# A change to a kernel

A Trainium2 kernel in Tile. Each change is traced through the code before it is run; then its result is given, and at the end why.

## The inputs

From the reference program:

~~~python
D_MODEL = 1024
BATCH = 1
SEQ = 256
DEPTH = 2
MIX_WIDTH = D_MODEL
GM_HEADS = 4
GM_WIDTH = MIX_WIDTH // 2
GM_HEAD_DIM = GM_WIDTH // GM_HEADS
GM_CHUNK = 128
GLA_HEADS = 4
GLA_WIDTH = MIX_WIDTH - GM_WIDTH
GLA_DV = GLA_WIDTH // GLA_HEADS
GLA_KEY_WIDTH = GLA_WIDTH // 2
GLA_DK = GLA_KEY_WIDTH // GLA_HEADS
GLA_GATE_RANK = 16
GLA_TAU = 16.0
GLA_CHUNK = 64
IN_COLS = 2 * GM_WIDTH + 2 * GLA_KEY_WIDTH + 2 * GLA_WIDTH + GLA_GATE_RANK
D_FF = 2816
N_EXPERTS = 8
TOP_K = 2
D_FF_EXPERT = 3584
N_DENSE = (DEPTH + 1) // 2
N_MOE = DEPTH // 2
LN_EPS = 1e-5
RMS_EPS = 1e-6
DEEPNORM_ALPHA = (2 * DEPTH) ** 0.25
DEEPNORM_BETA = (8 * DEPTH) ** -0.25
kernel_name = 'hybrid_gmlp_gla_deepnorm_moe'
_drawn_inputs = setup_inputs
def setup_inputs(seed: int = 0) -> dict:
    key = jax.random.key(seed)
    ks = jax.random.split(key, 22)
    nrm = jax.random.normal
    f32 = jnp.float32
    D = D_MODEL
    return {
        'x': nrm(ks[0], (BATCH, SEQ, D), f32),
        'w_in': nrm(ks[1], (DEPTH, D, IN_COLS), f32) * D ** -0.5,
        'gm_ws': nrm(ks[2], (DEPTH, GM_HEADS, GM_CHUNK, GM_CHUNK), f32) * GM_CHUNK ** -0.5,
        'gm_bs': 1.0 + 0.1 * nrm(ks[3], (DEPTH, GM_HEADS, GM_CHUNK), f32),
        'gm_ln_g': 1.0 + 0.1 * nrm(ks[4], (DEPTH, GM_WIDTH), f32),
        'gm_ln_b': 0.02 * nrm(ks[5], (DEPTH, GM_WIDTH), f32),
        'gla_wa2': nrm(ks[6], (DEPTH, GLA_GATE_RANK, GLA_KEY_WIDTH), f32) * GLA_GATE_RANK ** -0.5,
        'gla_ba': 0.1 * nrm(ks[7], (DEPTH, GLA_KEY_WIDTH), f32),
        'gla_norm_g': 1.0 + 0.1 * nrm(ks[8], (DEPTH, GLA_WIDTH), f32),
        'w_out': nrm(ks[9], (DEPTH, MIX_WIDTH, D), f32) * MIX_WIDTH ** -0.5 * DEEPNORM_BETA,
        'ln_mix_g': 1.0 + 0.1 * nrm(ks[10], (DEPTH, D), f32),
        'ln_mix_b': 0.02 * nrm(ks[11], (DEPTH, D), f32),
        'ffn_w_gate': nrm(ks[12], (N_DENSE, D, D_FF), f32) * D ** -0.5,
        'ffn_w_up': nrm(ks[13], (N_DENSE, D, D_FF), f32) * D ** -0.5,
        'ffn_w_down': nrm(ks[14], (N_DENSE, D_FF, D), f32) * D_FF ** -0.5 * DEEPNORM_BETA,
        'router_w': nrm(ks[15], (N_MOE, D, N_EXPERTS), f32) * D ** -0.5,
        'exp_w_gate': nrm(ks[16], (N_MOE, N_EXPERTS, D, D_FF_EXPERT), f32) * D ** -0.5,
        'exp_w_up': nrm(ks[17], (N_MOE, N_EXPERTS, D, D_FF_EXPERT), f32) * D ** -0.5,
        'exp_w_down': nrm(ks[18], (N_MOE, N_EXPERTS, D_FF_EXPERT, D), f32) * D_FF_EXPERT ** -0.5 * DEEPNORM_BETA,
        'ln_ffn_g': 1.0 + 0.1 * nrm(ks[19], (DEPTH, D), f32),
        'ln_ffn_b': 0.02 * nrm(ks[20], (DEPTH, D), f32),
    }
def setup_inputs(seed=0):
    import zlib
    import numpy as np
    out = dict(_drawn_inputs(seed))
    spreads = {}
    factors = {'gm_ln_b': 8.0, 'gla_ba': 5.099}
    for name, (base, spread) in spreads.items():
        noise = np.random.default_rng([zlib.crc32(name.encode()), seed]).standard_normal(out[name].shape)
        drawn = base * np.exp(spread * noise) if base else spread * noise
        out[name] = __import__('jax').numpy.asarray(drawn.astype(out[name].dtype))
    for name, factor in factors.items():
        out[name] = (out[name] * factor).astype(out[name].dtype)
    return out
~~~

## The kernel

This version passes the check below.

~~~python
from contextlib import ExitStack
import concourse.bass as bass
import concourse.tile as tile
from concourse import mybir
from concourse.masks import make_identity
from concourse._compat import with_exitstack
F32 = mybir.dt.float32
F32R = mybir.dt.float32r
I32 = mybir.dt.int32
AF = mybir.ActivationFunctionType
ALU = mybir.AluOpType
AX = mybir.AxisListType
P = 128
D = 1024
KT = D // P
DEPTH = 2
H = 4
FF = 2816
FE = 3584
NE = 8
ALPHA = float((2 * DEPTH) ** 0.25)
LN_EPS = 1e-5
RMS_EPS = 1e-6
TAU = 16.0
NS = 16
NX = 2
NR = 6
NC = 3
NQ = 5
NB2 = 10
NB1 = 7
NBT = 15
LEAD = 18
LEAD_E = 8
@with_exitstack
def trunk(ctx: ExitStack, tc: tile.TileContext, x, w_in, gm_ws, gm_bs, gm_ln_g, gm_ln_b, gla_wa2, gla_ba,
          gla_norm_g, w_out, ln_mix_g, ln_mix_b, ffn_g, ffn_u, ffn_d, router_w, exp_g, exp_u, exp_d,
          ln_ffn_g, ln_ffn_b, out):
    nc = tc.nc
    x = x[0]
    out = out[0]
    const = ctx.enter_context(tc.tile_pool(name="const", bufs=1))
    wt = ctx.enter_context(tc.tile_pool(name="wt", bufs=1))
    act = ctx.enter_context(tc.tile_pool(name="act", bufs=2))
    mix_only = ctx.enter_context(ExitStack())
    mix = mix_only.enter_context(tc.tile_pool(name="mix", bufs=1))
    ps_y = ctx.enter_context(tc.tile_pool(name="psy", bufs=4, space=bass.MemoryType.PSUM))
    ps_w = ctx.enter_context(tc.tile_pool(name="psw", bufs=4, space=bass.MemoryType.PSUM))
    def f4(name, dt=F32, shape=(P, D)):
        return act.tile(list(shape), dt, tag="f4", name=name, bufs=2)
    def s2(name, dt=F32, shape=(P, 512)):
        return act.tile(list(shape), dt, tag="s2", name=name, bufs=NB2)
    def s1(name, dt=F32, shape=(P, 256)):
        return mix.tile(list(shape), dt, tag="s1", name=name, bufs=NB1)
    def tiny(name, n, dt=F32):
        return act.tile([P, n], dt, tag="tiny", name=name, bufs=NBT, padded_shape=[P, 32])
    def psy(name, shape=(P, 512), dt=F32):
        return ps_y.tile(list(shape), dt, tag="y", name=name)
    def psw(name, shape=(P, 512), dt=F32):
        return ps_w.tile(list(shape), dt, tag="w", name=name)
    ctx.enter_context(tc.manual_schedule())
    xf = [f4(f"xin{tb}") for tb in range(2)]
    nc.sync.dma_start(xf[0], x[0:P, :])
    warm = const.tile([P, 1], F32, name="warm")
    nc.vector.memset(warm, 0.0)
    nc.scalar.activation(warm, warm, AF.Gelu)
    ident = const.tile([P, P], F32, name="ident")
    make_identity(nc, ident)
    tri = s2("tri")[:, 0:P]
    nc.gpsimd.memset(tri, 1.0 / TAU)
    nc.gpsimd.affine_select(tri, tri, pattern=[[1, P]], compare_op=ALU.is_ge, fill=0.0, base=0,
                            channel_multiplier=-1)
    nc.gpsimd.memset(tri[0:64, 64:128], 0.0)
    suf = s2("suf")[:, 0:P]
    nc.gpsimd.memset(suf, 1.0 / TAU)
    nc.gpsimd.affine_select(suf, suf, pattern=[[-1, P]], compare_op=ALU.is_ge, fill=0.0, base=-1,
                            channel_multiplier=1)
    nc.gpsimd.memset(suf[64:128, 0:64], 0.0)
    cmask = const.tile([P, 2], F32, name="cmask")
    nc.gpsimd.memset(cmask, 0.0)
    nc.gpsimd.memset(cmask[0:64, 0:1], 1.0)
    nc.gpsimd.memset(cmask[64:128, 1:2], 1.0)
    tri_r = mix.tile([P, P], F32R, name="tri_r")
    nc.vector.tensor_copy(tri_r, tri)
    suf_r = mix.tile([P, P], F32R, name="suf_r")
    nc.vector.tensor_copy(suf_r, suf)
    cind_r = const.tile([P, 2], F32R, name="cind_r")
    nc.vector.tensor_scalar(cind_r, cmask, 1.0 / TAU, None, op0=ALU.mult)
    mask_i = tri_r.bitcast(I32)
    mhalf = const.tile([P, 4], F32, name="mhalf")
    nc.gpsimd.memset(mhalf, -0.5)
    qbd = []
    scT = []
    for tb in range(2):
        t = mix.tile([P, 2, 2, P], F32, name=f"qbd{tb}")
        nc.gpsimd.memset(t, 0.0)
        qbd.append(t)
        t = mix.tile([P, H, P], F32, name=f"scT{tb}")
        nc.gpsimd.memset(t, 0.0)
        scT.append(t)
    idle = list(range(NS))
    room = [wt] * NS
    class Stream:
        def __init__(self):
            self.plan, self.index, self.parts, self.raw, self.held = [], {}, {}, {}, {}
            self.loaded = self.split = self.freed = 0
            self.hold = False
            self.now = self.at = 0
            self.lead, self.reserve = LEAD, NR
        def add(self, key, src, a, b, pieces=1, ticks=4):
            self.index[key] = len(self.plan)
            self.plan.append((src, a, b, pieces, self.at))
            self.at += ticks
        def cols(self, key, w, c0, n, pieces=(1, 1), ticks=None):
            v = w[:, c0:c0 + n].rearrange("(k p) n -> p k n", p=P)
            kk = 2048 // n
            for u in range(KT // kk):
                self.add((*key, u), v[:, u * kk:u * kk + kk, :], kk, n, pieces[u], ticks or kk)
        def rows(self, key, w, r0, ticks=4):
            self.add(key, w[r0:r0 + 256, :].rearrange("(k p) n -> p k n", p=P), 2, D, 1, ticks)
        def slot(self, name, dt, a, b):
            n = idle.pop(0)
            t = room[n].tile([P, 2048], dt, tag=f"w{n}", name=name)
            return t[:, 0:a * b].rearrange("p (a b) -> p a b", a=a), n
        def load(self):
            i = self.loaded
            src, a, b, pieces, _ = self.plan[i]
            self.raw[i] = r, _ = self.slot(f"r{i}", F32, a, b)
            n = a // pieces
            for q in range(0, a, n):
                nc.sync.dma_start(r[:, q:q + n, :], src[:, q:q + n, :])
            self.loaded += 1
        def convert(self):
            for _ in self.converting():
                pass
        def converting(self):
            i = self.split
            src, a, b, pieces, _ = self.plan[i]
            if i == self.loaded:
                self.load()
            r, slot = self.raw.pop(i)
            h, sh = self.slot(f"h{i}", F32R, a, b)
            l, sl = self.slot(f"l{i}", F32R, a, b)
            n = a // pieces
            for q in range(0, a, n):
                split(h[:, q:q + n, :], l[:, q:q + n, :], r[:, q:q + n, :])
                yield
            idle.append(slot)
            self.parts[i] = h, l
            self.held[i] = sh, sl
            self.split += 1
        def pump(self, most=100, lead=None):
            lead = lead or self.lead
            while True:
                while self.loaded < len(self.plan) and (
                        len(idle) > 1 + max(0, self.freed + self.reserve - self.split)):
                    self.load()
                if not most or self.split == len(self.plan) or len(idle) < 2:
                    break
                if self.plan[self.split][4] > self.now + lead:
                    break
                self.convert()
                most -= 1
        def get(self, key):
            i = self.index[key]
            while self.split <= i:
                self.convert()
            return self.parts[i]
        def free(self, key):
            assert self.index[key] == self.freed, (key, self.index[key], self.freed)
            self.parts.pop(self.freed)
            idle.extend(self.held.pop(self.freed))
            self.freed += 1
    W = Stream()
    class Task:
        def __init__(self, gen):
            self.gen, self.wait, self.over = gen, 0, False
            side.append(self)
            self.step()
        def step(self):
            try:
                self.wait = next(self.gen)
            except StopIteration:
                self.over = True
        def finish(self):
            while not self.over:
                self.step()
    side = []
    def tick(n=1):
        for _ in range(n):
            for t in list(side):
                if not t.over:
                    t.wait -= 1
                    if t.wait <= 0:
                        t.step()
            side[:] = [t for t in side if not t.over]
            W.now += 1
            W.pump(0 if W.hold else 100)
    def mm3(ps, xh, xl, wh, wl, start, stop):
        nc.tensor.matmul(ps, xh, wh, start=start, stop=False)
        nc.tensor.matmul(ps, xh, wl, start=False, stop=False)
        nc.tensor.matmul(ps, xl, wh, start=False, stop=stop)
    def split(dst_h, dst_l, src):
        nc.scalar.activation(dst_h, src, AF.Copy)
        nc.vector.tensor_tensor(dst_l, src, dst_h.bitcast(F32), op=ALU.subtract)
    def bcast(v, n):
        return v.rearrange("(o n) -> o n", o=1).broadcast_to([P, n])
    def load_gb(g, b, nm):
        r = []
        for v, n in ((g, "g"), (b, "b")):
            r.append([])
            for hf in range(2):
                t = s2(f"{n}{nm}{hf}")
                nc.gpsimd.dma_start(t, bcast(v[hf * 512:hf * 512 + 512], 512))
                r[-1].append(t)
        return r
    def rsqrt(dst, src, eps, n):
        nc.vector.tensor_scalar(dst, src, eps, None, op0=ALU.add)
        nc.gpsimd.tensor_tensor(dst, dst, mhalf[:, 0:n], op=ALU.pow)
    def norm(y, st, gt, bt, nm):
        mv = tiny(f"mv{nm}", 2)
        nc.vector.bn_aggr(mv, st)
        rs = tiny(f"rs{nm}", 1)
        rsqrt(rs, mv[:, 1:2], LN_EPS, 1)
        for hf in range(2):
            s = slice(hf * 512, hf * 512 + 512)
            nc.vector.scalar_tensor_tensor(y[:, s], y[:, s], mv[:, 0:1], gt[hf], op0=ALU.subtract, op1=ALU.mult)
            nc.vector.scalar_tensor_tensor(y[:, s], y[:, s], rs, bt[hf], op0=ALU.mult, op1=ALU.add)
    def to_T(tb, nm, xT):
        xh = act.tile([P, KT, P], F32R, tag="xh", name=f"xh{nm}{tb}")
        xl = act.tile([P, KT, P], F32R, tag="xl", name=f"xl{nm}{tb}")
        xT[tb] = xh, xl
        for hf in range(2):
            tp = psw(f"tp{nm}{tb}{hf}", (P, 4, P))
            for j in range(4):
                c = (hf * 4 + j) * P
                nc.tensor.transpose(tp[:, j, :], xf[tb][:, c:c + P], ident)
            split(xh[:, hf * 4:hf * 4 + 4, :], xl[:, hf * 4:hf * 4 + 4, :], tp)
            if hf == 0:
                yield 2
    def ln_T(py, tb, gb, nm, xT, lag, release):
        W.hold = True
        st = tiny(f"st{nm}{tb}", 12)
        for hf in range(2):
            s = slice(hf * 512, hf * 512 + 512)
            nc.vector.scalar_tensor_tensor(xf[tb][:, s], xf[tb][:, s], ALPHA, py[tb][hf], op0=ALU.mult, op1=ALU.add)
            nc.vector.bn_stats(st[:, hf * 6:hf * 6 + 6], xf[tb][:, s])
        norm(xf[tb], st, *gb, f"{nm}{tb}")
        if tb == 1:
            W.pump(1, 100)
        yield lag
        yield from to_T(tb, nm, xT)
        if release:
            W.hold = False
            W.pump()
    def boundary(mm, py, gb, nm, xT, release=True):
        W.lead = 100
        mm(0)
        W.lead = LEAD
        t0 = Task(ln_T(py, 0, gb, nm, xT, 8, False))
        mm(1)
        t0.finish()
        return Task(ln_T(py, 1, gb, nm, xT, 10, release))
    def products(keys, xT, n, nm, done, ready=None, paired=False):
        if paired:
            for i, key in enumerate(keys):
                ps = [psw(f"{nm}{i}{tb}") for tb in range(2)]
                for u in range(2):
                    wh, wl = W.get((*key, u))
                    for tb in range(2):
                        xh, xl = xT[tb]
                        for j in range(4):
                            k = 4 * u + j
                            mm3(ps[tb], xh[:, k, :], xl[:, k, :], wh[:, j, :], wl[:, j, :], k == 0, k == KT - 1)
                            tick()
                        if u == 1:
                            done(i, tb, ps[tb])
                    W.free((*key, u))
            return
        for tb in range(2):
            if tb == 1 and ready is not None:
                ready.finish()
            for i, key in enumerate(keys):
                p = psw(f"{nm}{i}{tb}")
                kk = 2048 // n
                for u in range(KT // kk):
                    wh, wl = W.get((*key, u))
                    xh, xl = xT[tb]
                    for j in range(kk):
                        k = u * kk + j
                        mm3(p[:, 0:n], xh[:, k, :], xl[:, k, :], wh[:, j, :], wl[:, j, :], k == 0, k == KT - 1)
                        tick()
                    if tb == 1:
                        W.free((*key, u))
                done(i, tb, p)
    def transposed_parts(sg, nm, kt):
        tp = psw(f"th{nm}", (P, 4, P))
        for j in range(kt):
            nc.tensor.transpose(tp[:, j, :], sg[:, j * P:(j + 1) * P], ident)
        ch = act.tile([P, 4, P], F32R, tag="ch", name=f"ch{nm}", bufs=4)
        cl = act.tile([P, 4, P], F32R, tag="cl", name=f"cl{nm}", bufs=4)
        split(ch[:, 0:kt, :], cl[:, 0:kt, :], tp[:, 0:kt, :])
        return ch, cl
    def row_mm(py, key, ck, cl, first, last):
        wh, wl = W.get(key)
        for j in range(2):
            for hf in range(2):
                s = slice(hf * 512, hf * 512 + 512)
                mm3(py[hf], ck[:, j, :], cl[:, j, :], wh[:, j, s], wl[:, j, s], first and j == 0, last and j == 1)
            tick(2)
    wa_h, wa_l, wa2 = [], [], []
    stage = const.tile([P, P], F32, name="stage")
    nc.gpsimd.memset(stage, 0.0)
    cols = const.tile([P, H * DEPTH], F32, name="cols")
    def column_vectors():
        stp = psy("stp", (P, P))
        nc.tensor.transpose(stp, stage, ident)
        nc.vector.tensor_copy(cols, stp[:, 0:H * DEPTH])
    def bs_col(l, h):
        return cols[:, H * l + h:H * l + h + 1]
    def small_weights(l, queue, lag):
        t = s2(f"wa{l}", F32, (P, KT, 16))
        queue.dma_start(t, w_in[l, :, 2560:2576].rearrange("(k p) n -> p k n", p=P))
        t2 = mix.tile([17, 256], F32, tag="wa2", name=f"wa2_{l}")
        queue.dma_start(t2[0:16, :], gla_wa2[l])
        queue.dma_start(t2[16:17, :], gla_ba[l:l + 1, :])
        th = mix.tile([P, KT, 16], F32R, tag="wah", name=f"wah{l}")
        tl = mix.tile([P, KT, 16], F32R, tag="wal", name=f"wal{l}")
        yield lag
        split(th, tl, t)
        wa_h.append(th)
        wa_l.append(tl)
        wa2.append(t2)
    rw_h = const.tile([P, KT, NE], F32R, name="rw_h")
    rw_l = const.tile([P, KT, NE], F32R, name="rw_l")
    def router_weights():
        t = s2("rw", F32, (P, KT, NE))
        nc.gpsimd.dma_start(t, router_w[0].rearrange("(k p) n -> p k n", p=P))
        yield 40
        split(rw_h, rw_l, t)
    def mixer_plan(l):
        if l == 0:
            W.cols(("qk", l), w_in[l], 1024, 512, (4, 2), 8)
            W.cols(("v", l), w_in[l], 1536, 512, ticks=8)
        else:
            W.cols(("qk", l), w_in[l], 1024, 512)
            W.cols(("v", l), w_in[l], 1536, 512)
            W.at += 16
        W.cols(("gv", l), w_in[l], 512, 512)
        W.cols(("gu", l), w_in[l], 0, 512)
        W.at += 16
        W.cols(("og", l), w_in[l], 2048, 512)
        W.at += 8
        W.rows(("wo", l, 0), w_out[l], 0, 8)
        for u in range(1, 4):
            W.rows(("wo", l, u), w_out[l], u * 256)
        W.at += 12
    def mixer_small(l, queue):
        gmg = s2(f"gmg{l}")
        gmb = s2(f"gmb{l}")
        wsn = s2(f"wsn{l}", F32, (P, H, P))
        ngb = s2(f"ngb{l}")
        queue.dma_start(gmg, bcast(gm_ln_g[l], 512))
        queue.dma_start(gmb, bcast(gm_ln_b[l], 512))
        queue.dma_start(wsn, gm_ws[l].rearrange("h t s -> t h s"))
        queue.dma_start(ngb, bcast(gla_norm_g[l], 512))
        nc.gpsimd.affine_select(wsn, wsn, pattern=[[0, H], [-1, P]], compare_op=ALU.is_ge, fill=0.0, base=0,
                                channel_multiplier=1)
        return gmg, gmb, wsn, ngb
    def mixer(l, xT, small, ready, nxT):
        gmg, gmb, wsn, ngb = small
        wsT = s2(f"wsT{l}", F32, (P, H, P))
        pms = [None, None]
        cat = [[None, None], [None, None]]
        tasks = {}
        def gated(i, tb, p):
            if i == 0:
                tasks["gv", tb] = Task(gated_v(tb, p))
            else:
                tasks["gu", tb] = Task(gated_u(tb, p))
        def gated_v(tb, p):
            gv = s2(f"gv{l}{tb}")
            nc.scalar.activation(gv, p, AF.Gelu)
            st = tiny(f"gst{l}{tb}", 24)
            mv = tiny(f"gmv{l}{tb}", 8)
            rs = tiny(f"grs{l}{tb}", 4)
            for h in range(H):
                nc.vector.bn_stats(st[:, h * 6:h * 6 + 6], gv[:, h * P:(h + 1) * P])
            for h in range(H):
                nc.vector.bn_aggr(mv[:, 2 * h:2 * h + 2], st[:, h * 6:h * 6 + 6])
            rsqrt(rs, mv.rearrange("p (h t) -> p h t", t=2)[:, :, 1], LN_EPS, 4)
            for h in range(H):
                s = slice(h * P, (h + 1) * P)
                nc.vector.scalar_tensor_tensor(gv[:, s], gv[:, s], mv[:, 2 * h:2 * h + 1], gmg[:, s],
                                               op0=ALU.subtract, op1=ALU.mult)
            for h in range(H):
                s = slice(h * P, (h + 1) * P)
                nc.vector.scalar_tensor_tensor(gv[:, s], gv[:, s], rs[:, h:h + 1], gmb[:, s],
                                               op0=ALU.mult, op1=ALU.add)
            if tb == 0:
                yield 4
                if l == 0:
                    column_vectors()
                tp = psy(f"wst{l}", (P, H, P))
                for h in range(H):
                    nc.tensor.transpose(tp[:, h, :], wsn[:, h, :], ident)
                nc.scalar.activation(wsT, tp, AF.Copy)
                yield 8
            else:
                yield 12
            pm = psy(f"pm{l}{tb}", (P, H, P))
            for h in range(H):
                nc.tensor.matmul(pm[:, h, :], wsT[:, h, :], gv[:, h * P:(h + 1) * P], start=True, stop=True)
            pms[tb] = pm
        def gated_u(tb, p):
            gu = s2(f"gu{l}{tb}")
            nc.scalar.activation(gu, p, AF.Gelu)
            yield 5
            tasks["gv", tb].finish()
            for h in range(H):
                s = slice(h * P, (h + 1) * P)
                nc.vector.scalar_tensor_tensor(gu[:, s], pms[tb][:, h, :], bs_col(l, h), gu[:, s],
                                               op0=ALU.add, op1=ALU.mult)
            yield 4
            cat[tb][0] = transposed_parts(gu, f"a{l}{tb}", 4)
        pqk = [None, None]
        vs = [None, None]
        ons = [None, None]
        def attend(i, tb, p):
            if i == 0:
                pqk[tb] = p
            else:
                vs[tb] = s2(f"v{l}{tb}")
                nc.scalar.activation(vs[tb], p, AF.Copy)
        def attention():
            yield 5 if l else 14
            z = psy(f"z{l}", (P, 2, 256))
            for tb in range(2):
                if tb == 1:
                    yield 6
                    if ready is not None:
                        ready.finish()
                xh, xl = xT[tb]
                pa = psy(f"pa{l}{tb}", (16, P))
                for k in range(KT):
                    mm3(pa, wa_h[l][:, k, :], wa_l[l][:, k, :], xh[:, k, :], xl[:, k, :], k == 0, k == KT - 1)
                aT = s1(f"aT{l}{tb}", F32, (17, P))
                nc.gpsimd.memset(aT, 1.0)
                nc.vector.tensor_copy(aT[0:16, :], pa)
                yield 5
                nc.tensor.matmul(z[:, tb, :], aT, wa2[l], start=True, stop=True)
            e = s2(f"e{l}", F32, (P, 2, 256))
            lh = s2(f"lh{l}", F32R, (P, 2, 256))
            ll = s2(f"ll{l}", F32R, (P, 2, 256))
            nc.scalar.activation(e, z, AF.Abs)
            nc.scalar.activation(e, e, AF.Exp, scale=-1.0)
            nc.scalar.activation(e, e, AF.Ln, bias=1.0)
            nc.vector.scalar_tensor_tensor(e, z, 0.0, e, op0=ALU.min, op1=ALU.subtract)
            split(lh, ll, e)
            yield 12
            pd = psy(f"pd{l}", (P, 2, 4))
            ebss, einvs = [], []
            for tb in range(2):
                pb = psy(f"pb{l}{tb}")
                for i, m in enumerate((tri_r, suf_r)):
                    o = pb[:, i * 256:i * 256 + 256]
                    nc.tensor.matmul(o, m, lh[:, tb, :], start=True, stop=False)
                    nc.tensor.matmul(o, m, ll[:, tb, :], start=False, stop=True)
                for p in range(2):
                    o = pd[:, tb, p * 2:p * 2 + 2]
                    nc.tensor.matmul(o, lh[:, tb, p * P:p * P + P], cind_r, start=True, stop=False)
                    nc.tensor.matmul(o, ll[:, tb, p * P:p * P + P], cind_r, start=False, stop=True)
                ebs = s2(f"ebs{l}{tb}")
                nc.scalar.activation(ebs, pb, AF.Exp)
                einv = s1(f"einv{l}{tb}")
                nc.scalar.activation(einv, pb[:, 0:256], AF.Exp, scale=-1.0)
                ebss.append(ebs)
                einvs.append(einv)
            dec = tiny(f"dec{l}", 8)
            nc.scalar.activation(dec, pd.rearrange("p a b -> p (a b)"), AF.Exp)
            yield 3
            qks, kdms, kTs = [], [], []
            for tb in range(2):
                ebs = ebss[tb]
                nc.vector.scalar_tensor_tensor(ebs[:, 0:256], pqk[tb][:, 0:256], 0.125, ebs[:, 0:256],
                                               op0=ALU.mult, op1=ALU.mult)
                kdm = s2(f"kdm{l}{tb}", F32, (P, 2, 256))
                for c in range(2):
                    if tb == 1 and c == 1:
                        continue
                    nc.vector.scalar_tensor_tensor(kdm[:, c, :], pqk[tb][:, 256:512], cmask[:, c:c + 1],
                                                   ebs[:, 256:512], op0=ALU.mult, op1=ALU.mult)
                nc.vector.tensor_tensor(ebs[:, 256:512], pqk[tb][:, 256:512], einvs[tb], op=ALU.mult)
                qks.append(ebs)
                kdms.append(kdm)
            for tb in range(2):
                yield 4
                pt = psy(f"qkT{l}{tb}")
                for j in range(4):
                    nc.tensor.transpose(pt[:, j * P:(j + 1) * P], qks[tb][:, j * P:(j + 1) * P], ident)
                kT = s1(f"kT{l}{tb}", F32, (P, 2, P))
                nc.scalar.activation(kT.rearrange("p a b -> p (a b)"), pt[:, 256:512], AF.Copy)
                for hh in range(2):
                    r = slice(64 * hh, 64 * hh + 64)
                    nc.scalar.activation(qbd[tb][r, :, hh, :], pt[r, 0:256].rearrange("p (a b) -> p a b", a=2),
                                         AF.Copy)
                kTs.append(kT)
            S = [None] * 4
            for c in range(3):
                tb = c // 2
                pk = psy(f"kv{l}{c}", (P, 2, 256))
                for p in range(2):
                    nc.tensor.matmul(pk[:, p, :], kdms[tb][:, c % 2, p * P:p * P + P],
                                     vs[tb][:, p * 256:p * 256 + 256], start=True, stop=True)
                s = s1(f"S{l}{c}", F32, (P, 2, P))
                for hh in range(2):
                    r = slice(64 * hh, 64 * hh + 64)
                    if c == 0:
                        nc.vector.tensor_copy(s[r], pk[r, :, hh * P:hh * P + P])
                    else:
                        for p in range(2):
                            d = tb * 4 + p * 2 + c % 2
                            nc.vector.scalar_tensor_tensor(s[r, p, :], S[c][r, p, :], dec[r, d:d + 1],
                                                           pk[r, p, hh * P:hh * P + P], op0=ALU.mult, op1=ALU.add)
                S[c + 1] = s
                yield 2
            for tb in range(2):
                psc = psy(f"sc{l}{tb}", (P, H, P))
                for p in range(2):
                    nc.tensor.matmul(psc[:, 2 * p:2 * p + 2, :], kTs[tb][:, p, :], qbd[tb][:, p, :, :],
                                     start=True, stop=True)
                nc.vector.copy_predicated(scT[tb], mask_i.unsqueeze(1).to_broadcast([P, H, P]), psc)
            for tb in range(2):
                yield 3
                po = psy(f"o{l}{tb}", (P, H, P))
                for h in range(H):
                    p, hh = divmod(h, 2)
                    for c in (2 * tb, 2 * tb + 1):
                        r = slice(64 * (c % 2), 64 * (c % 2) + 64)
                        nc.tensor.matmul(po[r, h, :], scT[tb][:, h, r], vs[tb][:, h * P:(h + 1) * P], start=True,
                                         stop=c == 0)
                        if c > 0:
                            nc.tensor.matmul(po[r, h, :], qbd[tb][:, p, hh, r], S[c][:, p, :], start=False, stop=True)
                sq = s2(f"sq{l}{tb}", F32, (P, H, P))
                nc.scalar.activation(sq, po, AF.Square)
                ms = tiny(f"ms{l}{tb}", 4)
                nc.vector.tensor_reduce(ms, sq, axis=AX.X, op=ALU.add)
                nc.vector.tensor_scalar(ms, ms, 1.0 / P, RMS_EPS, op0=ALU.mult, op1=ALU.add)
                nc.gpsimd.tensor_tensor(ms, ms, mhalf, op=ALU.pow)
                on = sq
                for h in range(H):
                    nc.vector.scalar_tensor_tensor(on[:, h, :], po[:, h, :], ms[:, h:h + 1],
                                                   ngb[:, h * P:(h + 1) * P], op0=ALU.mult, op1=ALU.mult)
                ons[tb] = on
        def out_gate(i, tb, p):
            tasks["og", tb] = Task(gate_o(tb, p))
        def gate_o(tb, p):
            sg = s2(f"sg{l}{tb}")
            nc.scalar.activation(sg, p, AF.Silu)
            tasks["att"].finish()
            nc.vector.tensor_tensor(sg, ons[tb].rearrange("p a b -> p (a b)"), sg, op=ALU.mult)
            yield 3
            cat[tb][1] = transposed_parts(sg, f"b{l}{tb}", 4)
        tasks["att"] = Task(attention())
        products([("qk", l), ("v", l)], xT, 512, f"qv{l}", attend, ready, l == 0)
        products([("gv", l), ("gu", l)], xT, 512, f"gm{l}", gated)
        products([("og", l)], xT, 512, f"og{l}", out_gate)
        if l == DEPTH - 1:
            mix_only.close()
            more = ctx.enter_context(tc.tile_pool(name="more", bufs=1))
            room.extend([more] * NX)
            idle.extend(range(NS, NS + NX))
        gb = load_gb(ln_mix_g[l], ln_mix_b[l], f"mix{l}")
        py = [[psy(f"wo{l}{tb}{hf}") for hf in range(2)] for tb in range(2)]
        def out_mm(u, tb):
            tasks["gu", tb].finish()
            if u >= 2:
                tasks["og", tb].finish()
            ch, cl = cat[tb][u // 2]
            s = slice(2 * (u % 2), 2 * (u % 2) + 2)
            row_mm(py[tb], ("wo", l, u), ch[:, s, :], cl[:, s, :], u == 0, u == 3)
            if tb == 1:
                W.free(("wo", l, u))
        out_mm(0, 0)
        out_mm(0, 1)
        return boundary(lambda tb: [out_mm(u, tb) for u in (1, 2, 3)], py, gb, f"m{l}", nxT,
                        l + 1 < DEPTH)
    def hidden(pg, pu, nm, n):
        sg = s2(f"sg{nm}")
        nc.scalar.activation(sg[:, 0:n], pg[:, 0:n], AF.Silu)
        nc.vector.tensor_tensor(sg[:, 0:n], pu[:, 0:n], sg[:, 0:n], op=ALU.mult)
        return sg
    GROUPS = [(c, min(512, FF - c)) for c in range(0, FF, 512)]
    def ffn_plan():
        for g, (c0, n) in enumerate(GROUPS):
            W.cols(("fg", g), ffn_g[0], c0, n)
            W.cols(("fu", g), ffn_u[0], c0, n)
            W.at += 16
            if 0 < g < len(GROUPS) - 1:
                for u in range(2):
                    W.rows(("fd", 2 * g - 2 + u), ffn_d[0], ((g - 1) * 2 + u) * 256, 8)
        for u in range(FF // 256 - 3, FF // 256):
            W.rows(("fd", u), ffn_d[0], u * 256)
        W.at += 12
    def ffn(xT, ready, nxT, between):
        nu = FF // 256
        py = [[psy(f"fy{tb}{hf}") for hf in range(2)] for tb in range(2)]
        hT = {}
        def down(u, tb):
            if (u // 2, tb, 0) in hT:
                hT[u // 2, tb, 0].finish()
            ch, cl = hT[u // 2, tb]
            s = slice(2 * (u % 2), 2 * (u % 2) + 2)
            row_mm(py[tb], ("fd", u), ch[:, s, :], cl[:, s, :], u == 0, u == nu - 1)
            if tb == 1:
                W.free(("fd", u))
        for g, (c0, n) in enumerate(GROUPS):
            pgs = {}
            def finish(tb, pu, g=g, n=n):
                sg = hidden(pgs[tb], pu, f"f{g}{tb}", n)
                yield 4
                hT[g, tb] = transposed_parts(sg, f"f{g}{tb}", n // P)
            def done(i, tb, p):
                if i == 0:
                    pgs[tb] = p
                else:
                    hT[g, tb, 0] = Task(finish(tb, p))
            products([("fg", g), ("fu", g)], xT, n, f"f{g}", done, ready if g == 0 else None)
            if g in between:
                between[g]()
            if 0 < g < len(GROUPS) - 1:
                for u in (2 * g - 2, 2 * g - 1):
                    for tb in range(2):
                        down(u, tb)
        gb = load_gb(ln_ffn_g[0], ln_ffn_b[0], "ffn0")
        return boundary(lambda tb: [down(u, tb) for u in range(nu - 3, nu)], py, gb, "f", nxT)
    NG = FE // 512
    def moe_plan():
        for e in range(NE):
            for g in range(NG):
                W.cols(("eg", e, g), exp_g[0, e], g * 512, 512)
                W.cols(("eu", e, g), exp_u[0, e], g * 512, 512)
                if e + g == 0:
                    W.at += 16
                if e + g:
                    pe, pg = (e, g - 1) if g else (e - 1, NG - 1)
                    for u in range(2):
                        W.rows(("ed", pe, pg, u), exp_d[0, pe], (pg * 2 + u) * 256)
        for u in range(2):
            W.rows(("ed", NE - 1, NG - 1, u), exp_d[0, NE - 1], ((NG - 1) * 2 + u) * 256)
    def moe_constants():
        iota = const.tile([P, P], F32, name="iota")
        nc.gpsimd.iota(iota, pattern=[[1, P]], base=0, channel_multiplier=0, allow_small_or_imprecise_dtypes=True)
        pri = const.tile([P, NE], F32, name="pri")
        nc.gpsimd.iota(pri, pattern=[[-1, NE]], base=NE, channel_multiplier=0, allow_small_or_imprecise_dtypes=True)
        ut = const.tile([P, P], F32, name="ut")
        nc.gpsimd.memset(ut, 1.0)
        nc.gpsimd.affine_select(ut, ut, pattern=[[1, P]], compare_op=ALU.is_ge, fill=0.0, base=-1,
                                channel_multiplier=-1)
        ones = const.tile([P, P], F32, name="ones")
        nc.gpsimd.memset(ones, 1.0)
        ecst = const.tile([P, 2], F32, name="ecst")
        nc.gpsimd.memset(ecst, 2.718281828459045)
        return iota, pri, ut, ones, ecst
    def moe(xT, ready, consts):
        iota, pri, ut, ones, ecst = consts
        lg = const.tile([P, 2, NE], F32, name="lg")
        plt = psy("plt", (P, 2, NE))
        lTs = []
        def logits(tb):
            xh, xl = xT[tb]
            pl = psy(f"lg{tb}", (NE, P))
            for k in range(KT):
                mm3(pl, rw_h[:, k, :], rw_l[:, k, :], xh[:, k, :], xl[:, k, :], k == 0, k == KT - 1)
            lT = s2(f"lT{tb}", F32, (NE, P))
            nc.scalar.activation(lT, pl, AF.Copy)
            lTs.append(lT)
        def bc(t):
            return t.to_broadcast([P, 2, NE])
        pri_b = pri.unsqueeze(1).to_broadcast([P, 2, NE])
        def first_max(src, nm):
            m = const.tile([P, 2, 1], F32, name=f"m{nm}")
            nc.vector.tensor_reduce(m, src, axis=AX.X, op=ALU.max)
            q = const.tile([P, 2, NE], F32, name=f"q{nm}")
            nc.vector.tensor_tensor(q, src, bc(m), op=ALU.is_equal)
            nc.vector.tensor_tensor(q, q, pri_b, op=ALU.mult)
            r = const.tile([P, 2, 1], F32, name=f"r{nm}")
            nc.vector.tensor_reduce(r, q, axis=AX.X, op=ALU.max)
            nc.vector.tensor_tensor(q, q, bc(r), op=ALU.is_equal)
            return m, q
        sel = const.tile([P, 2, NE], F32, name="sel")
        rk = const.tile([P, 2, NE], F32, name="rk")
        gates = const.tile([P, 2, NE], F32, name="gates")
        cnt_i = const.tile([P, 1], I32, name="cnt_i")
        x2 = [[None, None], [None, None]]
        def parts_of_x(tb):
            for part in range(2):
                x2[tb][part] = [s2(f"x2{part}{tb}{hf}", F32R) for hf in range(2)]
            for hf in range(2):
                split(x2[tb][0][hf], x2[tb][1][hf], xf[tb][:, hf * 512:hf * 512 + 512])
        def routing():
            yield 2
            logits(0)
            yield 14
            ready.finish()
            parts_of_x(0)
            logits(1)
            parts_of_x(1)
            yield 2
            for tb in range(2):
                nc.tensor.transpose(plt[:, tb, :], lTs[tb], ident[0:NE, 0:NE])
            nc.vector.tensor_copy(lg, plt)
            m1, oh1 = first_max(lg, "1")
            lg2 = const.tile([P, 2, NE], F32, name="lg2")
            nc.vector.scalar_tensor_tensor(lg2, oh1, -3.0e38, lg, op0=ALU.mult, op1=ALU.add)
            m2, oh2 = first_max(lg2, "2")
            nc.vector.tensor_tensor(sel, oh1, oh2, op=ALU.add)
            W.pump(1, 100)
            yield 6
            pr = psy("pr", (P, 2, NE))
            nc.tensor.matmul(pr[:, 0, :], ut, sel[:, 0, :], start=True, stop=True)
            nc.tensor.matmul(pr[:, 1, :], ut, sel[:, 1, :], start=True, stop=False)
            nc.tensor.matmul(pr[:, 1, :], ones, sel[:, 0, :], start=False, stop=True)
            pc = psy("pc", (P, NE))
            for tb in range(2):
                nc.tensor.matmul(pc, ones, sel[:, tb, :], start=tb == 0, stop=tb == 1)
            nc.vector.scalar_tensor_tensor(rk, pr, 1.0, sel, op0=ALU.add, op1=ALU.mult)
            nc.vector.tensor_scalar(rk, rk, -1.0, None, op0=ALU.add)
            experts[0].one_hot()
            W.pump(1, 100)
            yield 3
            yield from experts[0].gather()
            W.hold = False
            yield 60
            cnt = const.tile([P, 1], F32, name="cnt")
            nc.vector.tensor_reduce(cnt, pc, axis=AX.X, op=ALU.max)
            nc.vector.tensor_copy(cnt_i, cnt)
            w12 = const.tile([P, 2, 2], F32, name="w12")
            dl = const.tile([P, 2], F32, name="dl")
            nc.vector.tensor_tensor(dl, m2[:, :, 0], m1[:, :, 0], op=ALU.subtract)
            nc.gpsimd.tensor_tensor(dl, ecst, dl, op=ALU.pow)
            nc.vector.tensor_scalar(w12[:, 0, :], dl, 1.0, None, op0=ALU.add)
            nc.vector.reciprocal(w12[:, 0, :], w12[:, 0, :])
            nc.vector.tensor_tensor(w12[:, 1, :], dl, w12[:, 0, :], op=ALU.mult)
            for tb in range(2):
                nc.vector.tensor_scalar(gates[:, tb, :], oh1[:, tb, :], w12[:, 0, tb:tb + 1], None, op0=ALU.mult)
                nc.vector.scalar_tensor_tensor(gates[:, tb, :], oh2[:, tb, :], w12[:, 1, tb:tb + 1], gates[:, tb, :],
                                               op0=ALU.mult, op1=ALU.add)
                nc.vector.tensor_scalar(xf[tb], xf[tb], ALPHA, None, op0=ALU.mult)
        class Expert:
            def __init__(self, nm, rank, gate):
                self.nm, self.rank, self.gate = nm, rank, gate
                self.hT = {}
            def one_hot(self):
                nm = self.nm
                self.oh = act.tile([P, 2, P], F32R, tag="oh", name=f"oh{nm}")
                for tb in range(2):
                    nc.vector.tensor_scalar(self.oh[:, tb, :], iota, self.rank(tb), None, op0=ALU.is_equal)
            def pick(self, p, src):
                for j in range(4):
                    n = 0
                    for tb in range(2):
                        for part in range(2):
                            nc.tensor.matmul(p[:, j, :], src(tb, part, j), self.oh[:, tb, :], start=n == 0,
                                             stop=n == 3)
                            n += 1
            def gather_from_scratch(self):
                self.one_hot()
                yield 4
                yield from self.gather()
            def gather(self):
                nm = self.nm
                tp = psw(f"oht{nm}", (P, 2, P))
                for tb in range(2):
                    nc.tensor.transpose(tp[:, tb, :], self.oh[:, tb, :].bitcast(F32), ident)
                self.pt = act.tile([P, 2, P], F32R, tag="pt", name=f"pt{nm}")
                nc.scalar.activation(self.pt, tp, AF.Copy)
                xh = act.tile([P, KT, P], F32R, tag="xh", name=f"exh{nm}")
                xl = act.tile([P, KT, P], F32R, tag="xl", name=f"exl{nm}")
                self.x = xh, xl
                for hf in range(2):
                    p = psw(f"gx{nm}{hf}", (P, 4, P))
                    self.pick(p, lambda tb, part, j: x2[tb][part][hf][:, j * P:(j + 1) * P])
                    split(xh[:, hf * 4:hf * 4 + 4, :], xl[:, hf * 4:hf * 4 + 4, :], p)
                    if hf == 0:
                        yield 2
            def product(self, units, nm):
                xh, xl = self.x
                p = psw(nm)
                for u, ((wh, wl), free) in enumerate(units):
                    for j in range(4):
                        k = 4 * u + j
                        mm3(p, xh[:, k, :], xl[:, k, :], wh[:, j, :], wl[:, j, :], k == 0, k == KT - 1)
                        tick()
                    free()
                return p
            def finish(self, g, pg, pu):
                sg = hidden(pg, pu, f"e{self.nm}{g}", 512)
                yield 13
                self.hT[g] = transposed_parts(sg, f"e{self.nm}{g}", 4)
            def down(self, g, units):
                if g == 0:
                    self.y = [psy(f"ey{self.nm}{hf}") for hf in range(2)]
                ch, cl = self.hT[g]
                for u, ((wh, wl), free) in enumerate(units):
                    for j in range(2):
                        k = 2 * u + j
                        for hf in range(2):
                            s = slice(hf * 512, hf * 512 + 512)
                            mm3(self.y[hf], ch[:, k, :], cl[:, k, :], wh[:, j, s], wl[:, j, s],
                                g == 0 and k == 0, g == NG - 1 and k == 3)
                        tick(2)
                    free()
            def scatter(self):
                yp = []
                for hf in range(2):
                    yh = act.tile([P, 512], F32R, tag="ch", name=f"yh{self.nm}{hf}", bufs=4)
                    yl = act.tile([P, 512], F32R, tag="cl", name=f"yl{self.nm}{hf}", bufs=4)
                    split(yh, yl, self.y[hf])
                    yp.append((yh, yl))
                yield 3
                for hf in range(2):
                    yh, yl = yp[hf]
                    s = slice(hf * 512, hf * 512 + 512)
                    for tb in range(2):
                        p = psw(f"sc{self.nm}{hf}{tb}")
                        nc.tensor.matmul(p, self.pt[:, tb, :], yh, start=True, stop=False)
                        nc.tensor.matmul(p, self.pt[:, tb, :], yl, start=False, stop=True)
                        nc.vector.scalar_tensor_tensor(xf[tb][:, s], p, self.gate(tb), xf[tb][:, s],
                                                       op0=ALU.mult, op1=ALU.add)
                    yield 2
        def stream(keys):
            for key in keys:
                yield W.get(key), lambda: W.free(key)
        experts = [Expert(str(e), lambda tb, e=e: rk[:, tb, e:e + 1], lambda tb, e=e: gates[:, tb, e:e + 1])
                   for e in range(NE)]
        pgs = {}
        first = [None, None]
        tasks = {}
        def first_done(i, tb, p):
            if i == 0:
                pgs[tb] = p
                return
            sg = hidden(pgs[tb], p, f"e0_{tb}", 512)
            first[tb] = [act.tile([P, 512], F32R, tag=t, name=f"{t}e{tb}", bufs=4) for t in ("ch", "cl")]
            split(*first[tb], sg)
        W.reserve = NQ
        tasks["route"] = Task(routing())
        products([("eg", 0, 0), ("eu", 0, 0)], xT, 512, "e0", first_done, ready)
        while W.hold:
            tasks["route"].step()
        W.lead, W.reserve = LEAD_E, NC
        def first_hidden():
            yield 4
            p = psw("gh", (P, 4, P))
            experts[0].pick(p, lambda tb, part, j: first[tb][part][:, j * P:(j + 1) * P])
            ch = act.tile([P, 4, P], F32R, tag="ch", name="che0f", bufs=4)
            cl = act.tile([P, 4, P], F32R, tag="cl", name="cle0f", bufs=4)
            split(ch, cl, p)
            experts[0].hT[0] = ch, cl
        prev = (experts[0], 0)
        hidden_tasks = {}
        for e, ex in enumerate(experts):
            for g in range(NG):
                if (e, g) == (0, 0):
                    continue
                if g == 0:
                    tasks["gather", e].finish()
                pg = ex.product(stream([("eg", e, g, u) for u in range(2)]), f"eg{e}{g}")
                if (e, g) == (0, 1):
                    hidden_tasks[0, 0] = Task(first_hidden())
                pu = ex.product(stream([("eu", e, g, u) for u in range(2)]), f"eu{e}{g}")
                task = Task(ex.finish(g, pg, pu))
                px, pgr = prev
                if (int(px.nm), pgr) in hidden_tasks:
                    hidden_tasks[int(px.nm), pgr].finish()
                px.down(pgr, stream([("ed", int(px.nm), pgr, u) for u in range(2)]))
                if pgr == NG - 1:
                    Task(px.scatter())
                prev = (ex, g)
                hidden_tasks[e, g] = task
                if g == NG - 3 and e + 1 < NE:
                    tasks["gather", e + 1] = Task(experts[e + 1].gather_from_scratch())
        px, pgr = prev
        hidden_tasks[NE - 1, NG - 1].finish()
        px.down(pgr, stream([("ed", int(px.nm), pgr, u) for u in range(2)]))
        Task(px.scatter()).finish()
        most = nc.values_load(cnt_i[0:1, 0:1], min_val=0, max_val=2 * P)
        with tc.If(most > P):
            num = const.tile([P, 1], F32, name="num")
            nc.vector.memset(num, 0.0)
            eid = const.tile([P, NE], F32, name="eid")
            nc.vector.tensor_scalar(eid, pri, -1.0, float(NE), op0=ALU.mult, op1=ALU.add)
            with tc.For_i(0, NE) as ei:
                mine = tiny("mine", NE)
                nc.vector.tensor_scalar(mine, eid, num, None, op0=ALU.is_equal)
                rg = tiny("rg", 4)
                for i, t in enumerate((rk, gates)):
                    for tb in range(2):
                        pick = tiny(f"pick{i}{tb}", NE)
                        nc.vector.tensor_tensor(pick, t[:, tb, :], mine, op=ALU.mult)
                        nc.vector.tensor_reduce(rg[:, i * 2 + tb:i * 2 + tb + 1], pick, axis=AX.X, op=ALU.add)
                nc.vector.tensor_scalar(rg[:, 0:2], rg[:, 0:2], float(-P), None, op0=ALU.add)
                nc.vector.tensor_scalar(num, num, 1.0, None, op0=ALU.add)
                def w(t):
                    return t[0, bass.ds(ei, 1)].rearrange("o a b -> (o a) b")
                def units(plan):
                    own = Stream()
                    plan(own)
                    for key in list(own.index):
                        yield own.get(key), lambda: own.free(key)
                def cols_of(t, g):
                    return units(lambda o: o.cols((), w(t), g * 512, 512))
                def rows_of(g):
                    return units(lambda o: [o.rows((u,), w(exp_d), (g * 2 + u) * 256) for u in range(2)])
                ex = Expert("z", lambda tb: rg[:, tb:tb + 1], lambda tb: rg[:, 2 + tb:3 + tb])
                Task(ex.gather_from_scratch()).finish()
                for g in range(NG):
                    pg = ex.product(cols_of(exp_g, g), f"egz{g}")
                    pu = ex.product(cols_of(exp_u, g), f"euz{g}")
                    Task(ex.finish(g, pg, pu)).finish()
                    ex.down(g, rows_of(g))
                Task(ex.scatter()).finish()
    mixer_plan(0)
    ffn_plan()
    mixer_plan(1)
    moe_plan()
    W.load()
    nc.sync.dma_start(xf[1], x[P:2 * P, :])
    W.load()
    wa = small_weights(0, nc.sync, 0)
    next(wa)
    W.load()
    for l in range(DEPTH):
        nc.sync.dma_start(stage[H * l:H * l + H, :], gm_bs[l])
    small = mixer_small(0, nc.sync)
    pre = psy("pre", (P, P))
    for _ in range(14):
        nc.tensor.transpose(pre, ident, ident)
    xT = [None, None]
    u0 = W.converting()
    next(u0)
    for _ in to_T(0, "in", xT):
        pass
    for _ in u0:
        pass
    for _ in to_T(1, "in", xT):
        pass
    W.convert()
    W.convert()
    for _ in wa:
        pass
    W.pump()
    nxT = [None, None]
    ready = mixer(0, xT, small, None, nxT)
    xT, nxT = nxT, [None, None]
    def small_of_1():
        small.append(mixer_small(1, nc.gpsimd))
    small = []
    ready = ffn(xT, ready, nxT, {0: lambda: Task(small_weights(1, nc.gpsimd, 40)), 1: lambda: Task(router_weights()),
                                 2: small_of_1})
    xT, nxT = nxT, [None, None]
    ready = mixer(1, xT, small[0], ready, nxT)
    consts = moe_constants()
    moe(nxT, ready, consts)
    gb = load_gb(ln_ffn_g[1], ln_ffn_b[1], "ffn1")
    for tb in range(2):
        st = tiny(f"stz{tb}", 12)
        for hf in range(2):
            nc.vector.bn_stats(st[:, hf * 6:hf * 6 + 6], xf[tb][:, hf * 512:hf * 512 + 512])
        norm(xf[tb], st, *gb, f"z{tb}")
        for hf in range(2):
            s = slice(hf * 512, hf * 512 + 512)
            nc.sync.dma_start(out[tb * P:(tb + 1) * P, s], xf[tb][:, s])
_INS = ['x', 'w_in', 'gm_ws', 'gm_bs', 'gm_ln_g', 'gm_ln_b', 'gla_wa2', 'gla_ba', 'gla_norm_g', 'w_out',
        'ln_mix_g', 'ln_mix_b', 'ffn_w_gate', 'ffn_w_up', 'ffn_w_down', 'router_w', 'exp_w_gate', 'exp_w_up',
        'exp_w_down', 'ln_ffn_g', 'ln_ffn_b']
def kernel(**inputs):
    import numpy as np
    import concourse.bacc as bacc
    from concourse.bass_utils import run_bass_kernel_spmd
    nc = bacc.Bacc("TRN2", target_bir_lowering=False, num_devices=1, dynamic_dma_scratch_size=4096)
    arrays, args = {}, []
    for name in _INS:
        a = np.ascontiguousarray(inputs[name])
        arrays[f"in_{name}"] = a
        args.append(nc.dram_tensor(f"in_{name}", a.shape, mybir.dt.from_np(a.dtype), kind="ExternalInput").ap())
    args.append(nc.dram_tensor("out_0", (1, 256, D), F32, kind="ExternalOutput").ap())
    with tile.TileContext(nc) as tc:
        trunk(tc, *args)
    r = run_bass_kernel_spmd(nc, [arrays], core_ids=[0])
    return r.results[0]["out_0"]
~~~

## The check

Each version is built for the chip and then run in the instruction-level simulator with its race detector on. The run must end, and the outputs must be finite and agree with the reference within bounds. A version can fail by a data race, a semaphore race, a deadlock, NaN or inf, wrong values, a read of memory that it has not written, or a refusal by the build. The simulator fills memory that was never written with NaN and refuses most reads of bytes that still belong to an earlier tile. Tile gives a tile its slot at its first write; tiles of one tag take their slots in the order in which the code first writes them, while other ready work may be reordered; a deadlock over slots is found when the kernel is built.

## Change 1, to the kernel above

~~~diff
--- before.py
+++ after.py
@@ -30,6 +30,7 @@
 NB2 = 10
 NB1 = 7
 NBT = 15
+YH = 13
 LEAD = 18
 LEAD_E = 8
 @with_exitstack
@@ -796,7 +797,7 @@
                 return p
             def finish(self, g, pg, pu):
                 sg = hidden(pg, pu, f"e{self.nm}{g}", 512)
-                yield 13
+                yield YH
                 self.hT[g] = transposed_parts(sg, f"e{self.nm}{g}", 4)
             def down(self, g, units):
                 if g == 0:
@@ -823,7 +824,7 @@
                     yh, yl = yp[hf]
                     s = slice(hf * 512, hf * 512 + 512)
                     for tb in range(2):
-                        p = psw(f"sc{self.nm}{hf}{tb}")
+                        p = (psw, psy)[hf](f"sc{self.nm}{hf}{tb}")
                         nc.tensor.matmul(p, self.pt[:, tb, :], yh, start=True, stop=False)
                         nc.tensor.matmul(p, self.pt[:, tb, :], yl, start=False, stop=True)
                         nc.vector.scalar_tensor_tensor(xf[tb][:, s], p, self.gate(tb), xf[tb][:, s],
@@ -881,6 +882,9 @@
                 hidden_tasks[e, g] = task
                 if g == NG - 3 and e + 1 < NE:
                     tasks["gather", e + 1] = Task(experts[e + 1].gather_from_scratch())
+        gb, _ = W.slot("gb", F32, 2, D)
+        for i, v in enumerate((ln_ffn_g[1], ln_ffn_b[1])):
+            nc.sync.dma_start(gb[:, i, :], bcast(v, D))
         px, pgr = prev
         hidden_tasks[NE - 1, NG - 1].finish()
         px.down(pgr, stream([("ed", int(px.nm), pgr, u) for u in range(2)]))
@@ -921,6 +925,7 @@
                     Task(ex.finish(g, pg, pu)).finish()
                     ex.down(g, rows_of(g))
                 Task(ex.scatter()).finish()
+        return [[gb[:, i, hf * 512:hf * 512 + 512] for hf in range(2)] for i in range(2)]
     mixer_plan(0)
     ffn_plan()
     mixer_plan(1)
@@ -962,8 +967,7 @@
     xT, nxT = nxT, [None, None]
     ready = mixer(1, xT, small[0], ready, nxT)
     consts = moe_constants()
-    moe(nxT, ready, consts)
-    gb = load_gb(ln_ffn_g[1], ln_ffn_b[1], "ffn1")
+    gb = moe(nxT, ready, consts)
     for tb in range(2):
         st = tiny(f"stz{tb}", 12)
         for hf in range(2):
~~~

### Trace

1. The hunks, in order.
 - `YH = 13` is a new module constant.
 - `yield 13` becomes `yield YH` in `finish`.
 - `scatter` takes its PSUM tile from `(psw, psy)[hf]`: hf=0 stays on tag `w`, hf=1 moves to tag `y` (4 banks).
 - Before the last `down`, `W.slot("gb", F32, 2, D)` takes one 2048-element weight slot, and two sync DMAs fill it.
 - `moe` returns four half views.
 - `load_gb(... "ffn1")`, four `s2` tiles filled by gpsimd DMAs after the `If`, is gone. The tail uses the returned `gb`.

2. `YH`: no local of that name exists in `trunk`; `scatter` uses lowercase `yh`. The value is 13, so task timing is unchanged. Closed.

3. Shape of the scatter tile: `psy(name)` defaults to (P, 512) F32, which is 2048 bytes or one bank, the same as `psw`. The two matmuls write it with start=True then stop=True. The vector op reads one PSUM operand `p`, with `xf` in SBUF. The Trainium skill's PSUM page limits VectorE to one PSUM tensor input, and that limit is kept. Each tile has its own bank, so `start` clears no bits of an open `ey` group.

4. Can tag `y` run out or form a cycle?
 - Expert e holds `ey{e}0`, `ey{e}1`. Their last `down` is traced at (e+1, g=0), then `Task(px.scatter())` emits both splits, which are the last reads of the `ey` tiles.
 - After 3 ticks the two hf=0 products come, and 2 ticks later the two `y` tiles `sc{e}10` and `sc{e}11`. Each is read by the vector op right behind its matmuls.
 - The next `y` tiles are `ey{e+1}`, created by `down(0)` at (e+1, g=1), after 16 product ticks. First-write order is therefore ey e (2), sc e (2), ey e+1 (2), and every waited-for release is traced earlier.

5. Expert 0: does `pc` of routing still hold a bank? Its read comes 60 ticks after `W.hold = False`. Each group gives 16 product ticks plus 8 from `down`, so the read falls about group g=3 of expert 0. Until then `pc` + two `ey` make three banks. Scatter 0 is traced at e=1, with `pc`, `pr` and `plt` all read. Closed.

6. Last expert and overflow loop. `Task(px.scatter()).finish()` emits everything at once, ey 7 (2) then sc 7 (2), with reads directly behind. In the `For_i` body, `ey z` takes two banks, the splits read them, then two `sc z` tiles follow. At most four are needed and none stays open.

7. Is an idle weight slot available for `gb`?
 - There are NS + NX = 18 slots.
 - At the end of the loop, eg(7,6), eu(7,6) and ed(7,5) are freed, leaving two plan units, ed(7,6,0) and ed(7,6,1). Converted, they hold 4 slots; raw, 2. So `idle` has at least 14 entries and `pop(0)` succeeds.
 - If those units still need converting after the pop, 13 or more slots remain.

8. Could anyone overwrite `gb`? Index n leaves `idle` and is never put in `held` or appended again, so no later tile uses tag `w{n}`. The overflow `Stream` objects share `idle`, now 17 after the final frees. One unit needs three slots, and each is given back by `own.free`, so the loop has room. The DMAs' wait for the former tile in `w{n}` concerns reads traced before its `free`, so the sync queue cannot block on later work.

9. Operands of the new DMAs. `slot` gives `t[:, 0:2048]` seen as (P, 2, 1024). `gb[:, i, :]` is (P, 1024), `bcast(v, D)` is (P, 1024) with partition step 0, F32 to F32. No cast and no accumulate, so the sync queue is legal per the Trainium skill's DMA page; a source may repeat. The destination names each element once.

10. The views: i=0 is gain, i=1 is bias, each `hf*512:hf*512+512`. `norm(xf[tb], st, *gb, ...)` unpacks `gt`, `bt` in that order, as `load_gb` did. All 2048 columns are written before the reads.

11. `gb` is written before the `If` and read after it, perhaps with the DMA in flight when the loop begins. Tile tracks the tile's write and generates the waits, and loop edges drain before a semaphore reset. The `return` stands outside the `If`, so both paths use the same tile. Nothing printed breaks this, though it is the least visible dependency.

12. Removed `load_gb`: only the final `norm` read its four `s2` tiles, and tag `s2` merely loses users.

13. No fault was found. The riskiest new access is the read of `gb` across the conditional loop. It is closed by `n = idle.pop(0)` with no matching return, plus Tile's tracked dependency on the DMA. The forecast is a pass.

Verdict before the run: it passes the check (chance of passing: 90 in 100).

### Result

The version passed the check.

## Why change 1 passed

A near version deadlocked:

~~~text
DeadlockException: Deadlock detected!
Tile bffn10_10734 (needed by I-10735, InstDMACopy from kernel.py::215) is waiting for a slot of tag 's2' of pool 'act' (bufs=10); all of that tag's slots are held by gffn10_10730, gffn11_10732, x2000_3290, x2001_3291, x2010_3325, x2011_3326, x2100_3292, x2101_3293, x2110_3327, x2111_3328.
If the tiles on a line above must be live at the same time, raise bufs= for their tag or give some of them another tag.
  line 991, in kernel: with tile.TileContext(nc) as tc:
~~~

From that version to this one:

~~~diff
--- before.py
+++ after.py
@@ -207,5 +207,5 @@
     def bcast(v, n):
         return v.rearrange("(o n) -> o n", o=1).broadcast_to([P, n])
-    def load_gb(g, b, nm, queue=nc.gpsimd):
+    def load_gb(g, b, nm):
         r = []
         for v, n in ((g, "g"), (b, "b")):
@@ -213,5 +213,5 @@
             for hf in range(2):
                 t = s2(f"{n}{nm}{hf}")
-                queue.dma_start(t, bcast(v[hf * 512:hf * 512 + 512], 512))
+                nc.gpsimd.dma_start(t, bcast(v[hf * 512:hf * 512 + 512], 512))
                 r[-1].append(t)
         return r
@@ -883,5 +883,7 @@
                 if g == NG - 3 and e + 1 < NE:
                     tasks["gather", e + 1] = Task(experts[e + 1].gather_from_scratch())
-        gb = load_gb(ln_ffn_g[1], ln_ffn_b[1], "ffn1", nc.sync)
+        gb, _ = W.slot("gb", F32, 2, D)
+        for i, v in enumerate((ln_ffn_g[1], ln_ffn_b[1])):
+            nc.sync.dma_start(gb[:, i, :], bcast(v, D))
         px, pgr = prev
         hidden_tasks[NE - 1, NG - 1].finish()
@@ -924,5 +926,5 @@
                     ex.down(g, rows_of(g))
                 Task(ex.scatter()).finish()
-        return gb
+        return [[gb[:, i, hf * 512:hf * 512 + 512] for hf in range(2)] for i in range(2)]
     mixer_plan(0)
     ffn_plan()
~~~

The easiest place to break is where gain and bias get their memory, because the loads now come before the last `down` and the overflow block. `parts_of_x` fills eight `s2` tiles: two parts, two `tb`, two `hf`. They are still needed there: `Task(ex.gather_from_scratch()).finish()` inside `tc.If(most > P)` reads `x2[tb][part][hf]` through `pick`. With `NB2 = 10`, two slots remain.

The near version called `load_gb` at that point, which needs four `s2` tiles that live until the final `norm`. Its message shows this count: `gffn10` and `gffn11` took the last two slots, the eight `x2` tiles hold the others, and `bffn10` waits. The `x2` tiles cannot be released before their reads in the later block, and the gain tiles wait for the tail. That the early load blocks the traced work behind it is the likely closing of the cycle; the message names only the holders.

This version uses `gb, _ = W.slot("gb", F32, 2, D)`: one 2048-element weight slot, none of tag `s2`. At least 14 of the 18 indices are idle there, and 17 remain for the overflow streams after the final frees, against three per unit. The two free `s2` slots stay for `hidden`. The original kernel was protected by calling `load_gb` after the block. The rule, that slots stay held until the last reader, comes from the message and the code.

On a chip. No chip run of this version is shown, and a pass in the simulator leaves that open.

The trace in hindsight. The forecast was right. Steps 7 and 8 decided it: the weight slots recount to 18, at least 14 idle before the pop, 17 for the overflow loop, three per unit. The result settles the doubt of step 11 in the simulator only for the path that the run took. One clause of step 8 is false, without effect on the verdict: `own.free` gives back only the two held slots of a unit, and the raw slot goes back earlier, by `idle.append(slot)` in `converting`. The gap is step 12: "tag `s2` merely loses users" is true, but the trace never counts the eight `x2` tiles that live into the overflow block against 10 slots, which is why an early load into `s2` would fail. It therefore closed the real choice from one side only. Step 11 rested partly on Tile's tracking rather than a printed line.

To carry over. When a load is moved ahead of a conditional block, count the tiles of its tag that the block still reads, add those that must live past it, and compare with `bufs`, leaving free slots for the block's own tiles of that tag; if another pool is used instead, recount its free slots for the block's own work.
